# A change to a kernel

A Trainium2 kernel in Tile for eight cores. Each change is traced through the code before it is run; then its result is given, and at the end why.

## The inputs

From the reference program:

~~~python
D_MODEL = 1024
BATCH = 1
SEQ = 256
DEPTH = 4
HEAD_DIM = 64
N_HEADS = D_MODEL // HEAD_DIM
D_FF = 2816
NORM_EPS = 1e-6
N_MIXERS = 3
REL_BUCKETS = 32
REL_MAX_DIST = 1024
QBLK = 128
A_KV_HEADS = 2
A_WINDOW = 128
B_KV_GROUPS = 4
CMP_LEN = 32
CMP_STRIDE = 16
CMP_HIDDEN = 256
SLC_BLK = 64
SLC_TOPK = 16
B_WINDOW = 512
B_QCHUNK = 128
MOBA_BLK = 256
MOBA_TOPK = 3
MOBA_QCHUNK = 64
NEG = -1e30
TINY = 1e-30
A_IN = N_HEADS * HEAD_DIM + 2 * A_KV_HEADS * HEAD_DIM
B_IN = N_HEADS * HEAD_DIM + 6 * B_KV_GROUPS * HEAD_DIM + 3 * N_HEADS
C_IN = 3 * N_HEADS * HEAD_DIM
N_A_LAYERS = (DEPTH + 2) // 3
N_B_LAYERS = (DEPTH + 1) // 3
N_C_LAYERS = DEPTH // 3
kernel_name = "hybrid_swa_nsa_moba_macaron"
_drawn_inputs = setup_float32
def setup_float32(seed: int = 0) -> dict:
    key = jax.random.key(0)
    ks = jax.random.split(key, 16)
    f32 = jnp.float32
    hd = N_HEADS * HEAD_DIM
    def nrm(k, shape, fan_in):
        return jax.random.normal(k, shape, f32) * fan_in ** -0.5
    return {
        "x": jax.random.normal(ks[0], (BATCH, SEQ, D_MODEL), f32),
        "rel_bias": 0.5 * jax.random.normal(ks[1], (REL_BUCKETS, N_HEADS), f32),
        "norm_g": 1.0 + 0.05 * jax.random.normal(ks[2], (DEPTH, 6, D_MODEL), f32),
        "ffn_w_in": nrm(ks[3], (DEPTH, 2, D_MODEL, 2 * D_FF), D_MODEL),
        "ffn_w_out": nrm(ks[4], (DEPTH, 2, D_FF, D_MODEL), D_FF),
        "a_w_in": nrm(ks[5], (N_A_LAYERS, D_MODEL, A_IN), D_MODEL),
        "a_w_out": nrm(ks[6], (N_A_LAYERS, hd, D_MODEL), hd),
        "a_sinks": jax.random.normal(ks[7], (N_A_LAYERS, N_HEADS), f32),
        "b_w_in": nrm(ks[8], (N_B_LAYERS, D_MODEL, B_IN), D_MODEL),
        "b_w_out": nrm(ks[9], (N_B_LAYERS, hd, D_MODEL), hd),
        "b_cmp_pos": 0.5 * jax.random.normal(ks[10], (N_B_LAYERS, 2, CMP_LEN, HEAD_DIM), f32),
        "b_cmp_w1": nrm(ks[11], (N_B_LAYERS, 2, CMP_LEN * HEAD_DIM, CMP_HIDDEN), CMP_LEN * HEAD_DIM),
        "b_cmp_w2": nrm(ks[12], (N_B_LAYERS, 2, CMP_HIDDEN, HEAD_DIM), CMP_HIDDEN),
        "c_w_in": nrm(ks[13], (N_C_LAYERS, D_MODEL, C_IN), D_MODEL),
        "c_w_out": nrm(ks[14], (N_C_LAYERS, hd, D_MODEL), hd),
    }
def setup_float32(seed=0):
    import zlib
    import numpy as np
    out = dict(_drawn_inputs(seed))
    spreads = {}
    factors = {}
    for name, (base, spread) in spreads.items():
        noise = np.random.default_rng([zlib.crc32(name.encode()), seed]).standard_normal(out[name].shape)
        drawn = base * np.exp(spread * noise) if base else spread * noise
        out[name] = __import__('jax').numpy.asarray(drawn.astype(out[name].dtype))
    for name, factor in factors.items():
        out[name] = (out[name] * factor).astype(out[name].dtype)
    return out
def setup_inputs():
    return {k: jnp.asarray(v).astype(jnp.bfloat16) for k, v in setup_float32(0).items()}
~~~

## The kernel

This version passes the check below. Parts that the changes do not touch are left out, as marked.

~~~python
import numpy as np
import ml_dtypes
import concourse.bass as bass
import concourse.tile as tile
from concourse import mybir
BF = mybir.dt.bfloat16
F32 = mybir.dt.float32
I32 = mybir.dt.int32
ACT = mybir.ActivationFunctionType
ALU = mybir.AluOpType
# ... lines 11 to 16 stand in the diff
FC = FF // 8
DEPTH = 4
MAGIC = 1597163007.0
RC0, RC1, RC2 = 1.91755947, -1.33602820, 0.418452658
BUCKET_STARTS = [(i, i) for i in range(17)] + [
    (21, 17), (27, 18), (35, 19), (46, 20), (59, 21), (77, 22), (99, 23),
# ... lines 23 to 32 left out
def _constants():
    ident = np.eye(128, dtype=np.float32)
# ... lines 35 to 41 left out
                onehot[32, col] = NEG
            else:
                onehot[_bucket_of(dist), col] = 1.0
    cmp_mask = np.zeros((128, 32), dtype=np.float32)
    for half in range(2):
        for q in range(128):
# ... lines 48 to 53 stand in the diff
    ones = np.ones((128, 16), dtype=np.float32)
    return np.concatenate([ident, flip, onehot, cmp_mask, eps, ones], axis=1)
def interleave(*streams):
    live = []
    for n, g in enumerate(streams):
        if g is not None:
            t = next(g, None)
            if t is not None:
# ... lines 62 to 67 stand in the diff
        else:
            first[0] = max(t, first[0])
class _Kernel:
    def __init__(self, tc, ins, out):
        self.tc, self.nc, self.ins, self.out = tc, tc.nc, ins, out
# ... lines 73 to 81 left out
    def plan_weights(self):
        ins, pid, W = self.ins, self.pid, self.wpool
        def ffn(i, w):
            t_in = W.tile([128, 8, 2, FC], BF, name="w_in", tag="w_in", bufs=3)
            t_out = W.tile([128, 3, D], BF, name="w_out", tag="w_out", bufs=3)
            src = ins["ffn_w_in"][i, w].rearrange("(k p) (u f) -> p k u f", p=128, u=2)
            srco = ins["ffn_w_out"][i, w]
            jobs = []
            for k in range(8):
                jobs.append((t_in[:, k], src[:, k, :, bass.ds(pid * FC, FC)], 128 * 2 * FC * 2))
            for t in range(3):
                m = min(128, FC - t * 128)
                jobs.append((t_out[0:m, t, :], srco[bass.ds(pid * FC + t * 128, m), :], m * D * 2))
            return (t_in, t_out), jobs
        def wo(name, j):
            t = W.tile([128, D], BF, name="w_mix_out", tag="w_mix_out", bufs=2)
            return t, [(t[:], ins[name][j, bass.ds(pid * 128, 128), :], 128 * D * 2)]
        def cols(t, c0, src, start, n):
            return (t[:, :, c0:c0 + n], src[:, :, bass.ds(start, n)], 1024 * n * 2)
        def mix_a(j):
            t = W.tile([128, 8, 320], BF, name="w_mix", tag="w_mix", bufs=2)
            src = ins["a_w_in"][j].rearrange("(k p) f -> p k f", p=128)
            g = self.nc.s_assert_within(pid >> 2, 0, 1) * 64
            jobs = [
                cols(t, 0, src, pid * 128, 128),
                cols(t, 128, src, g + 1024, 64),
                cols(t, 192, src, g + 1024, 64),
                cols(t, 256, src, g + 1152, 64),
            ]
            o, more = wo("a_w_out", j)
            return (t, o), jobs + more
        def mix_b():
            t = W.tile([128, 8, 776], BF, name="w_mix", tag="w_mix", bufs=2)
            src = ins["b_w_in"][0].rearrange("(k p) f -> p k f", p=128)
            g = self.nc.s_assert_within(pid >> 1, 0, 3) * 64
            jobs = [cols(t, 0, src, pid * 128, 128)]
            c = 128
            for idx in (0, 0, 1, 1, 2, 2, 4, 4, 3, 5):
# ... lines 120 to 125 stand in the diff
                s1 = ins["b_cmp_w1"][0, kv].rearrange("(i p) c -> p i c", p=128)
                for q in range(2):
                    jobs.append((w1[:, kv, q * 8:q * 8 + 8, :], s1[:, q * 8:q * 8 + 8, :], 1024 * 512))
# ... lines 129 to 136 stand in the diff
            jobs = [cols(t, u * 128, src, pid * 128 + u * 1024, 128) for u in range(3)]
            o, more = wo("c_w_out", 0)
            return (t, o), jobs + more
# ... lines 140 to 145 stand in the diff
        self.order = order
        self.next_group = 0
    def next_job(self):
        while not self.queue:
            if self.next_group >= len(self.order):
                return None
            key, make = self.order[self.next_group]
            self.next_group += 1
            tiles, jobs = make()
            self.loaded[key] = tiles
            self.queue = [(key, job) for job in jobs]
        return self.queue.pop(0)
    def pump(self, nbytes, after=None, stop_after=None):
        while nbytes > 0:
            job = self.next_job()
            if job is None:
                return
            key, (dst, src, size) = job
            d = self.nc.sync.dma_start(out=dst, in_=src)
            if after is not None:
                self.sync_dep(d, after)
            nbytes -= size
    def weights(self, key):
        while key not in self.loaded or any(k == key for k, _ in self.queue):
            self.pump(1)
        return self.loaded[key]
# ... lines 172 to 175 left out
    def all_to_all(self, half, src):
        r = self.recv[half]
        sem = self.sem()
        inc = self.cc.remote_dma_broadcast_einops(
            r[:], src, remote_sem=sem, rearrange="R p S f -> S p R f")
        self.cc.wait_inc(sem, inc, acquire=[r[:]])
        return r
    def all_gather(self, half, src):
        g = self.hbuf[half]
        sem = self.sem()
        inc = self.cc.remote_dma_broadcast_einops(
            g[:], src, remote_sem=sem, repeat="R p f -> S p R f")
        self.cc.wait_inc(sem, inc, acquire=[g[:]])
        return g
    def hk(self, half, k):
# ... lines 191 to 194 left out
    def rsqrt_ops(self, v, times):
        S = self.small
# ... lines 197 to 218 left out
        nc.tensor.matmul(v, eps, scale, start=True, stop=False)
# ... lines 220 to 222 left out
    def raw_gather(self, half, i, j):
        nc, S = self.nc, self.small
        x = self.x[half]
        hg = S.tile([128, 8, 16], BF, name="hg")
# ... lines 227 to 231 left out
    def scale_ops(self, half, sq, t_ms, times):
        nc, S = self.nc, self.small
# ... lines 234 to 245 left out
        self.pump(self.slot_bytes, after=last)
    def scale_gather(self, half, r):
        dst = self.rall[half]
        sem = self.sem()
        inc = self.cc.remote_dma_broadcast_einops(dst[:], r[:], remote_sem=sem, repeat="R p f -> S p R f")
# ... lines 251 to 253 left out
    def tail(self, half, i, j, ffn, nxt):
        nc, S = self.nc, self.small
        yield 1.34
        r = self.recv[half]
        ps = self.psum.tile([128, 8, 16], F32, name="ps_y", tag="py", bufs=1)
# ... lines 259 to 279 left out
        nc.vector.scalar_tensor_tensor(t[:], self.yq[1][:].unsqueeze(1).broadcast_to([128, 8, 16]), RC0, u[:],
                                       ALU.add, ALU.mult)
        yield 4.15
        xn = self.xpool.tile([128, 8, 16], F32, name="xn", tag=f"x{half}")
        nc.vector.tensor_tensor(xn[:], t[:], self.x[half][:], ALU.add)
        self.x[half] = xn
        yield 4.5
        if nxt is None:
# ... lines 288 to 290 left out
        yield from self.scale_ops(half, sq, 4.75, (5.1, 5.3, 5.5, 5.7, 5.9, 6.1))
    def send_partial(self, half, ysb):
        self.all_to_all(half, ysb[:].rearrange("p s k t -> p s (k t)"))
    def project(self, half, lhs, rhs, nk, t0, t1):
        nc = self.nc
        yield t0
        banks = [self.psum.tile([128, 4, 128], F32, name="ps_c", tag="pc", bufs=2) for _ in range(2)]
        for t in range(nk):
            if t == nk - 1:
                yield t1
            for k in range(8):
                nc.tensor.matmul(banks[k // 4][:, k % 4, :], lhs(t, k), rhs(t),
                                 start=(t == 0 and k % 4 == 0), stop=(t == nk - 1),
                                 skip_group_check=True)
        ysb = self.work.tile([128, 8, 8, 16], BF, name="ysb")
        out = ysb[:].rearrange("p s k t -> p k s t")
        src = [banks[b][:].rearrange("p k (s t) -> p k s t", s=8) for b in range(2)]
# ... lines 308 to 316 stand in the diff
        nc = self.nc
        w_in, w_out = self.weights(("ffn", i, w))
        aT = self.work.tile([128, 3, 128], BF, name="aT")
        def rows(t):
            return min(128, FC - t * 128)
# ... lines 322 to 326 left out
        def gemm(t, u):
            m = rows(t)
            ps = self.psum.tile([128, 128], F32, name="ps_a", tag="pa", bufs=4)
            banks[t, u] = ps
            for k in range(8):
                nc.tensor.matmul(ps[0:m, :], w_in[:, k, u, t * 128:t * 128 + m], self.hk(half, k),
                                 start=(k == 0), stop=(k == 7))
        def act(t, stage):
            m = rows(t)
            if stage == 0:
                g[t] = self.work.tile([128, 128], F32, name="g")
                nc.vector.tensor_tensor(g[t][0:m], banks[t, 0][0:m], self.rb(half, m), ALU.mult)
            elif stage == 1:
                th[t] = self.work.tile([128, 128], F32, name="th")
                nc.scalar.activation(th[t][0:m], g[t][0:m], ACT.Tanh, scale=0.5)
                if t == 0:
                    nc.scalar.activation(th[t][0:m], th[t][0:m], ACT.Copy, bias=1.0)
# ... lines 344 to 346 left out
            else:
                if t == 0:
                    nc.gpsimd.tensor_tensor(aT[0:m, t, :], th[t][0:m], p[t][0:m], ALU.mult)
                else:
                    nc.vector.scalar_tensor_tensor(aT[0:m, t, :], th[t][0:m], 1.0, p[t][0:m], ALU.add, ALU.mult)
        for t in range(3):
            for u in range(2):
                events.append((mm[t][u], gemm, t, u))
            for stage in range(4):
                events.append((silu[t][stage], act, t, stage))
        out = self.project(
# ... lines 358 to 361 left out
        early = next(out)
        events.append((early, None, 0, 0))
        events.sort(key=lambda e: e[0])
        t_out = None
        for t, fn, x, y in events:
            if t_out is not None and t_out <= t:
                yield t_out
                t_out = next(out)
            yield t
            if fn is None:
                t_out = next(out)
            else:
# ... lines 374 to 379 stand in the diff
        self.nc.vector.tensor_tensor(out, ps, r, ALU.mult)
    def lin_T(self, half, w, c0):
        ps = self.psum.tile([128, 128], F32, name="ps_q", tag="pa", bufs=4)
        for k in range(8):
            self.nc.tensor.matmul(ps[:], w[:, k, c0:c0 + 128], self.hk(half, k), start=(k == 0), stop=(k == 7))
        return ps
    def lin_N(self, half, w, c0, n):
        ps = self.psum.tile([128, 128], F32, name="ps_n", tag="pa", bufs=4)
        for k in range(8):
            self.nc.tensor.matmul(ps[0:n, :], w[:, k, c0:c0 + n], self.hk(half, k), start=(k == 0), stop=(k == 7))
        return ps
    def v_evac(self, half, ps, n):
        vT = self.work.tile([128, 128], BF, name="vT")
        self.scaled(vT[0:n, :], ps[0:n, :], half)
        return vT
    def flipped(self, vT, n):
# ... lines 396 to 443 stand in the diff
        m = min(n, 128)
        pT = self.work.tile([128, 256], BF, name="pT", bufs=6)
        if engine is self.nc.vector:
            engine.tensor_copy(pT[0:m, 0:nk * 128], ps[0:m, :])
# ... lines 448 to 523 stand in the diff
        return qT
# ... lines 525 to 537 stand in the diff
            self.kw = self.kvp.tile([128, 256], BF, name="kTw", tag="kT1")
            self.vN = self.kvp.tile([128, 2, 134], BF, name="vNb", tag="vN")
# ... lines 540 to 706 stand in the diff
        for b in range(2):
            ps = self.psum.tile([16, 4, 128], F32, name="ps_f", tag="py", bufs=1)
            for k in range(4):
                nc.tensor.transpose(ps[:, k, :], self.x[half][:, b * 4 + k, :], self.ident32[:])
            if b == 0:
                nc.vector.tensor_copy(fin[:, 0:512], ps[:].rearrange("p k t -> p (k t)"))
            else:
                nc.scalar.activation(fin[:, 512:1024], ps[:].rearrange("p k t -> p (k t)"), ACT.Copy)
        sem = self.sem()
        dst = self.fin[half]
        inc = self.cc.remote_dma_broadcast_einops(dst[:], fin[:], remote_sem=sem, repeat="R p f -> S (R p) f")
        self.cc.wait_inc(sem, inc, acquire=[dst[:]])
        nc.sync.dma_start(out=self.out[0, half * 128:half * 128 + 128, :], in_=dst[:])
    def setup(self):
        nc, C, ins = self.nc, self.const, self.ins
        pid = self.pid
        xin = C.tile([32, D], BF, name="xin")
# ... lines 724 to 727 left out
        cst = C.tile([128, consts.shape[1]], BF, name="cst")
        nc.scalar.dma_start(out=cst[:], in_=cdram[:, :])
        self.ident = cst[:, 0:128]
        self.flip = cst[:, 128:256]
        onehot = cst[:, 256:1024]
        self.cmask = cst[:, 1024:1056]
# ... lines 734 to 751 left out
        sraw = C.tile([128, 2, 2], BF, name="sraw")
        for j in range(2):
            s = ins["a_sinks"][j:j + 1, bass.ds(pid * 2, 2)]
            nc.sync.dma_start(out=sraw[:, j, :], in_=s.broadcast_to([128, 2]))
        self.pump(3 * 262144 + 400000)
        self.ident32 = C.tile([128, 128], F32, name="ident32")
        nc.vector.tensor_copy(self.ident32[:], self.ident)
        psx = self.psum.tile([128, 8, 32], BF, name="ps_x", tag="pc", bufs=2)
        for k in range(8):
            nc.tensor.transpose(psx[:, k, :], xin[:, k * 128:k * 128 + 128], self.ident[0:32, 0:32])
        self.x = []
        for h in range(2):
            xt = self.xpool.tile([128, 8, 16], F32, name="xn", tag=f"x{h}")
            nc.vector.tensor_copy(xt[:], psx[:, :, h * 16:h * 16 + 16])
            self.x.append(xt)
        psg = self.psum.tile([128, 192], BF, name="ps_g", tag="pc", bufs=2)
        nc.tensor.transpose(psg[:, 0:128], graw[:, 0, :], self.ident)
        nc.tensor.transpose(psg[:, 128:192], graw[0:64, 1, :], self.ident[0:64, 0:64])
        self.gains = C.tile([128, 192], F32, name="gains")
        nc.vector.tensor_copy(self.gains[:], psg[:])
        pre = []
        for h in range(2):
            pre.append(self.raw_gather(h, 0, 0))
        for h in range(2):
            for _ in self.scale_ops(h, pre[h], 0, (0,) * 6):
                pass
        self.gains_h = C.tile([128, 192], F32, name="gains_h")
        nc.scalar.activation(self.gains_h[:], psg[:], ACT.Copy, scale=0.5)
        psp = self.psum.tile([128, 32], BF, name="ps_p", tag="pa", bufs=4)
# ... lines 781 to 790 stand in the diff
            nc.tensor.matmul(pse[:], tab[:], onehot[0:33, v * 384:v * 384 + 384], start=True, stop=True)
            nc.vector.tensor_copy(etile[:, v * 384:v * 384 + 384], pse[:])
        ed = self.dpool.tile([2, 768], BF, name="ed")
        nc.scalar.dma_start(out=ed[:], in_=etile[:])
        biases = []
        for v in range(2):
            b = C.tile([128, 2, 256], BF, name=f"bias{v}")
            base = ed[:, v * 384:v * 384 + 384]
            src = bass.AP(base.tensor, base.offset, [[1, 128], [768, 2], [1, 256]])
            nc.scalar.dma_start(out=b[:], in_=src)
            biases.append(b)
        self.bias_a, self.bias_b = biases
    def run(self):
        tc, nc = self.tc, self.nc
        with (
            tc.sbuf_pool(name="const", bufs=1) as self.const,
            tc.sbuf_pool(name="weights", bufs=1) as self.wpool,
            tc.sbuf_pool(name="work", bufs=3) as self.work,
            tc.sbuf_pool(name="small", bufs=4) as self.small,
            tc.sbuf_pool(name="xs", bufs=2) as self.xpool,
            tc.sbuf_pool(name="kv", bufs=2) as self.kvp,
            tc.psum_pool(name="psum", bufs=1) as self.psum,
# ... lines 813 to 846 left out
~~~

## The check

Each version is built for the chip and then run in the instruction-level simulator with its race detector on. The run must end, and the outputs must be finite and agree with the reference within bounds. A version can fail by a data race, a semaphore race, a deadlock, NaN or inf, wrong values, a read of memory that it has not written, or a refusal by the build. The simulator fills memory that was never written with NaN and refuses most reads of bytes that still belong to an earlier tile. Tile gives a tile its slot at its first write; tiles of one tag take their slots in the order in which the code first writes them, while other ready work may be reordered; a deadlock over slots is found when the kernel is built. The race detector takes semaphore waits and drains, with what follows from them, as order. Queue order serves between TensorE's matmuls and transposes, except in the row-tile case below; on another engine it does not order a compute instruction's write after an earlier compute instruction's read, whatever the distance. It also counts as data races, when nothing orders them, two engines on one PSUM bank and 32-partition quadrant, reads included; two matmuls from different row tiles of one tiling mode into one bank and quadrant; and two Pool instructions in which different Q7 cores both read or both write the same 16 partitions, the cores being counted from each operand's start partition. A wait on an engine's compute instruction covers its earlier compute instructions. Most reads of SBUF or PSUM bytes last written under another tensor's name are refused, padding included.

## Change 1, to the kernel above

~~~diff
--- before.py
+++ after.py
@@ -11,6 +11,7 @@
 AX = mybir.AxisListType
 GROUPS = [list(range(8))]
 NEG = -1e30
+CLAMP = -1e29
 EPS = 1e-6
 D = 1024
 FF = 2816
@@ -48,6 +49,8 @@
             for n in range(15):
                 if n * 16 + 31 > half * 128 + q:
                     cmp_mask[q, half * 16 + n] = NEG
+        for n in range(7 if half == 0 else 15, 16):
+            cmp_mask[:, half * 16 + n] = CLAMP
     eps = np.zeros((128, 128), dtype=np.float32)
     eps[0] = float(np.float32(EPS).astype(ml_dtypes.bfloat16))
     eps[1] = EPS - eps[0]
@@ -62,6 +65,20 @@
                 live.append([t, n, g])
     while live:
         first = min(live, key=lambda e: (e[0], e[1]))
+        t = next(first[2], None)
+        if t is None:
+            live.remove(first)
+        else:
+            first[0] = max(t, first[0])
+def merged(*streams):
+    live = []
+    for n, g in enumerate(streams):
+        t = next(g, None)
+        if t is not None:
+            live.append([t, n, g])
+    while live:
+        first = min(live, key=lambda e: (e[0], e[1]))
+        yield first[0]
         t = next(first[2], None)
         if t is None:
             live.remove(first)
@@ -120,6 +137,10 @@
                 jobs.append(cols(t, c, src, g + 1024 + idx * 256, 64))
                 c += 64
             jobs.append(cols(t, c, src, pid * 6 + 2560, 6))
+            o, more = wo("b_w_out", 0)
+            return (t, o), jobs + more
+        def cmp():
+            jobs = []
             w1 = W.tile([128, 2, 16, 256], BF, name="w_cmp1", tag="w_cmp1", bufs=1)
             w2 = W.tile([128, 2, 2, 2, 64], BF, name="w_cmp2", tag="w_cmp2", bufs=1)
             for kv in range(2):
@@ -129,8 +150,7 @@
                 s2 = ins["b_cmp_w2"][0, kv].rearrange("(h p) c -> p h c", p=128)
                 for dup in range(2):
                     jobs.append((w2[:, kv, :, dup, :], s2, 256 * 128))
-            o, more = wo("b_w_out", 0)
-            return (t, w1, w2, o), jobs + more
+            return (w1, w2), jobs
         def mix_c():
             t = W.tile([128, 8, 384], BF, name="w_mix", tag="w_mix", bufs=2)
             src = ins["c_w_in"][0].rearrange("(k p) f -> p k f", p=128)
@@ -140,6 +160,8 @@
         order = []
         for i in range(DEPTH):
             kind, j = i % 3, i // 3
+            if i == 1:
+                order.append(("cmp", cmp))
             order.append((("ffn", i, 0), lambda i=i: ffn(i, 0)))
             order.append((("mix", i), [lambda j=j: mix_a(j), mix_b, mix_c][kind]))
             order.append((("ffn", i, 1), lambda i=i: ffn(i, 1)))
@@ -308,9 +330,9 @@
         yield t1 + 0.35
         nc.scalar.activation(out[:, 0:4], src[0], ACT.Copy)
         yield t1 + 0.55
-        nc.vector.tensor_copy(out[:, 4:7], src[1][:, 0:3])
-        yield t1 + 0.8
-        nc.scalar.activation(out[:, 7:8], src[1][:, 3:4], ACT.Copy)
+        nc.vector.tensor_copy(out[:, 4:8, 0:6], src[1][:, :, 0:6])
+        yield t1 + 0.6
+        nc.scalar.activation(out[:, 4:8, 6:8], src[1][:, :, 6:8], ACT.Copy)
         yield t1 + 1.0
         self.send_partial(half, ysb)
     def ffn(self, half, i, w):
@@ -374,6 +396,8 @@
                 fn(x, y)
         yield t_out
         yield from out
+        if (i, w) == (1, 0):
+            self.pos_bias(half)
     def scaled(self, out, ps, half, lo=0):
         n = out.shape[0]
         r = self.rall[half][lo:lo + n].rearrange("p r t -> p (r t)")
@@ -396,48 +420,35 @@
         pt = self.psum.tile([128, 128], BF, name="ps_nt", tag="pa", bufs=4)
         self.nc.tensor.transpose(pt[:, 0:n], vT[0:n, :], self.ident[0:n, 0:n])
         return pt[:, 0:n]
-    def scores(self, half, hd, qT, kT, bias):
+    def score_bias(self, half, hd, bias, sink=None):
         nc = self.nc
         nk = half + 1
-        lo = hd * 64
-        ps = self.psum.tile([128, nk * 128], F32, name="ps_s", tag="pc", bufs=2)
-        nc.tensor.matmul(ps[:], qT[lo:lo + 64, :], kT[lo:lo + 64, 0:nk * 128], start=True, stop=False,
-                         skip_group_check=True)
+        ps = self.psum.tile([128, 512], F32, name="ps_s", tag="pc", bufs=2)
         for kt in range(nk):
             off = (half - kt) * 128
             nc.tensor.matmul(ps[:, kt * 128:kt * 128 + 128], bias[:, hd, off:off + 128], self.flip[:],
+                             start=(kt == 0), stop=False, skip_group_check=True)
+        if sink is not None:
+            nc.tensor.matmul(ps[:, nk * 128:nk * 128 + 1], self.ident[:], sink[:, hd:hd + 1],
                              start=False, stop=True, skip_group_check=True)
         return ps
-    def row_max(self, ps, sink=None, clamp=None):
-        nc, S = self.nc, self.small
-        nm = S.tile([128, 1], F32, name="nm", bufs=8)
-        nc.vector.tensor_reduce(nm[:], ps, AX.X, ALU.max, negate=True)
-        if sink is not None:
-            nc.vector.tensor_tensor(nm[:], nm[:], sink[1], ALU.min)
-        if clamp is not None:
-            nc.vector.tensor_scalar(nm[:], nm[:], clamp, None, ALU.min)
-        return nm
-    def exps(self, ps, nm, n, sink=None):
-        nc, S = self.nc, self.small
-        es = None
-        if sink is not None:
-            es = S.tile([128, 1], F32, name="es", bufs=8)
-            nc.scalar.activation(es[:], sink[0], ACT.Exp, bias=nm[:])
-        p = self.work.tile([128, 256], BF, name="p_exp", bufs=6)
-        den = S.tile([128, 1], F32, name="den", bufs=8)
-        nc.scalar.activation(p[:, 0:n], ps, ACT.Exp, bias=nm[:], accum_out=den[:])
-        return p, den, es
-    def diag(self, scale):
-        d = self.work.tile([128, 128], BF, name="diag", bufs=6)
-        self.nc.vector.tensor_scalar(d[:], self.ident[:], scale, None, ALU.mult)
-        return d
-    def transposed(self, p, n, d):
+    def score_add(self, ps, hd, qT, kT, n):
+        lo = hd * 64
+        self.nc.tensor.matmul(ps[:, 0:n], qT[lo:lo + 64, :], kT[lo:lo + 64, 0:n], start=False, stop=True,
+                              skip_group_check=True)
+    def row_max(self, nm, ps):
+        self.nc.vector.tensor_reduce(nm, ps, AX.X, ALU.max, negate=True)
+    def exps(self, ps, nm, den, n):
+        p = self.work.tile([128, 258], BF, name="p_exp", bufs=6)
+        self.nc.scalar.activation(p[:, 0:n], ps[:, 0:n], ACT.Exp, bias=nm, accum_out=den)
+        return p
+    def p_transposed(self, p, n):
         nc = self.nc
         nk = -(-n // 128)
         m = min(n, 128)
-        ps = self.psum.tile([128, nk * 128], F32, name="ps_t", tag="pa", bufs=4)
+        ps = self.psum.tile([128, nk * 128], BF, name="ps_t", tag="pa", bufs=4)
         for kt in range(nk):
-            nc.tensor.matmul(ps[0:m, kt * 128:kt * 128 + 128], p[:, kt * 128:kt * 128 + m], d[:], start=True, stop=True)
+            nc.tensor.transpose(ps[0:m, kt * 128:kt * 128 + 128], p[:, kt * 128:kt * 128 + m], self.ident[:])
         return ps
     def evacuated(self, ps, n, engine):
         nk = -(-n // 128)
@@ -448,76 +459,82 @@
         else:
             engine.activation(pT[0:m, 0:nk * 128], ps[0:m, :], ACT.Copy)
         return pT
-    def inverse(self, den, es):
+    def plain_mixer(self, half, w, wo, nv, vcol, bias, sink=None):
         nc, S = self.nc, self.small
-        rd = S.tile([128, 1], F32, name="rd", bufs=8)
-        if es is not None:
-            nc.vector.tensor_scalar(rd[:], den[:], es[:], 1e-30, ALU.add, ALU.max)
-        else:
-            nc.vector.tensor_scalar(rd[:], den[:], 1e-30, None, ALU.max)
-        nc.vector.reciprocal(rd[:], rd[:])
-        return rd
-    def plain_mixer(self, half, w, wo, nv, vcol, bias, sinks=None):
-        nc = self.nc
         nk = half + 1
         n = nk * 128
+        nx = n if sink is None else n + 1
         yield 0.0
         if half == 0:
             self.kT = self.kvp.tile([128, 256], BF, name="kT", tag="kT0")
             self.vN = self.kvp.tile([128, 2, 134], BF, name="vN", tag="vN")
         kT, vN = self.kT, self.vN
         psq = self.lin_T(half, w, 0)
-        yield 0.45
+        yield 0.5
         psk = self.lin_T(half, w, 128)
-        yield 0.9
+        yield 1.0
         psv = self.lin_N(half, w, 256, nv)
-        yield 1.2
+        yield 1.3
         qT = self.q_evac(half, psq)
-        yield 1.4
+        yield 1.5
         self.scaled(kT[:, half * 128:half * 128 + 128], psk[:], half)
-        yield 1.6
+        sc = [self.score_bias(half, hd, bias, sink) for hd in range(2)]
+        yield 1.7
         vT = self.v_evac(half, psv, nv)
-        yield 1.8
-        sc = [self.scores(half, hd, qT, kT, bias) for hd in range(2)]
-        yield 2.1
+        yield 1.9
+        for hd in range(2):
+            self.score_add(sc[hd], hd, qT, kT, n)
+        nm = S.tile([128, 2], F32, name="nm", bufs=8)
+        den = S.tile([128, 2], F32, name="den", bufs=8)
+        p = []
+        yield 2.2
+        self.row_max(nm[:, 0:1], sc[0][:, 0:nx])
+        yield 2.3
         pvn = self.flipped(vT, nv)
-        sink = [None if sinks is None else (sinks[0][:, hd:hd + 1], sinks[1][:, hd:hd + 1]) for hd in range(2)]
-        nm = []
+        yield 2.55
+        self.row_max(nm[:, 1:2], sc[1][:, 0:nx])
+        yield 2.7
+        p.append(self.exps(sc[0], nm[:, 0:1], den[:, 0:1], nx))
+        yield 3.0
+        p.append(self.exps(sc[1], nm[:, 1:2], den[:, 1:2], nx))
+        yield 3.1
+        nc.scalar.activation(vN[:, half, 0:nv], pvn, ACT.Copy)
+        yield 3.2
+        pts = [self.p_transposed(p[0], n)]
+        yield 3.5
+        pT = [self.evacuated(pts[0], n, nc.vector)]
+        yield 3.6
+        pts.append(self.p_transposed(p[1], n))
+        rd = S.tile([128, 2], F32, name="rd", bufs=8)
+        yield 3.75
+        nc.vector.tensor_scalar(rd[:], den[:], 1e-30, None, ALU.max)
+        yield 3.8
+        pT.append(self.evacuated(pts[1], n, nc.scalar))
+        yield 3.95
+        nc.vector.reciprocal(rd[:], rd[:])
+        po = self.psum.tile([128, 3, 2, 64], F32, name="ps_o", tag="py", bufs=1)
         for hd in range(2):
-            yield 2.15 + 0.3 * hd
-            nm.append(self.row_max(sc[hd][:], sink[hd]))
-        yield 2.5
-        nc.scalar.activation(vN[:, half, 0:nv], pvn, ACT.Copy)
-        pd = []
-        for hd in range(2):
-            yield 2.7 + 0.3 * hd
-            pd.append(self.exps(sc[hd][:], nm[hd], n, sink[hd]))
-        dg = []
-        for hd in range(2):
-            yield 3.15 + 0.3 * hd
-            rd = self.inverse(pd[hd][1], pd[hd][2])
-            yield 3.45 + 0.3 * hd
-            dg.append(self.diag(rd[:]))
-        pT = []
-        pts = []
-        for hd in range(2):
-            yield 3.6 + 0.3 * hd
-            pts.append(self.transposed(pd[hd][0], n, dg[hd]))
-        for hd in range(2):
-            yield 4.0 + 0.3 * hd
-            pT.append(self.evacuated(pts[hd], n, nc.scalar if hd == 0 else nc.vector))
-        po = self.psum.tile([128, 128], F32, name="ps_o", tag="py", bufs=1)
-        for hd in range(2):
-            yield 4.3 + 0.3 * hd
+            yield 3.85 + 0.25 * hd
             for kt in range(nk):
-                nc.tensor.matmul(po[hd * 64:hd * 64 + 64, :], vN[:, kt, vcol(hd):vcol(hd) + 64],
-                                 pT[hd][:, kt * 128:kt * 128 + 128], start=(kt == 0), stop=(kt == nk - 1))
-        yield from self.attn_out(half, po, wo, 4.8)
-    def attn_out(self, half, po, wo, t0):
+                nc.tensor.matmul(po[:, 0, hd, :], pT[hd][:, kt * 128:kt * 128 + 128],
+                                 vN[:, kt, vcol(hd):vcol(hd) + 64], start=(hd == 0 and kt == 0),
+                                 stop=(kt == nk - 1), skip_group_check=True)
+        yield 4.3
+        o = self.work.tile([128, 2, 64], BF, name="o_gated", bufs=6)
+        nc.vector.tensor_tensor(o[:], po[:, 0], rd[:].unsqueeze(2).broadcast_to([128, 2, 64]), ALU.mult)
+        yield 4.6
+        yield from self.attn_out(half, [o], wo, 4.6)
+    def attn_out(self, half, os, wo, t0):
+        nc = self.nc
         yield t0
+        pt = self.psum.tile([128, 128], F32, name="ps_ot", tag="pa", bufs=4)
+        for n, o in enumerate(os):
+            nc.tensor.matmul(pt[:], o[:].rearrange("p h d -> p (h d)"), self.ident[:],
+                             start=(n == 0), stop=(n == len(os) - 1))
+        yield t0 + 0.25
         oT = self.work.tile([128, 128], BF, name="oT")
-        self.nc.vector.tensor_copy(oT[:], po[:])
-        yield from self.project(half, lambda t, k: wo[:, k * 128:k * 128 + 128], lambda t: oT[:], 1, t0 + 0.25, t0 + 0.3)
+        nc.vector.tensor_copy(oT[:], pt[:])
+        yield from self.project(half, lambda t, k: wo[:, k * 128:k * 128 + 128], lambda t: oT[:], 1, t0 + 0.5, t0 + 0.55)
     def q_evac(self, half, ps):
         qT = self.work.tile([128, 128], BF, name="qT")
         self.nc.vector.scalar_tensor_tensor(qT[:], ps[:], 0.125, self.rb(half, 128), ALU.mult, ALU.mult)
@@ -525,13 +542,24 @@
     def mixer_a(self, half, i):
         w, wo = self.weights(("mix", i))
         j = i // 3
-        return self.plain_mixer(half, w, wo, 64, lambda hd: 0, self.bias_a, (self.sink[:, j], self.nsink[:, j]))
+        return self.plain_mixer(half, w, wo, 64, lambda hd: 0, self.bias_a, self.sink[:, j])
     def mixer_c(self, half, i):
         w, wo = self.weights(("mix", i))
         return self.plain_mixer(half, w, wo, 128, lambda hd: hd * 64, self.bias_b)
+    def pos_bias(self, kv):
+        nc = self.nc
+        w1, _ = self.weights("cmp")
+        ps = self.psum.tile([128, 2], F32, name="ps_pb", tag="pa", bufs=4)
+        for hh in range(2):
+            for q in range(16):
+                nc.tensor.matmul(ps[:, hh:hh + 1], w1[:, kv, q, hh * 128:hh * 128 + 128],
+                                 self.posT[:, kv * 16 + q:kv * 16 + q + 1],
+                                 start=(hh == 0 and q == 0), stop=(q == 15), skip_group_check=True)
+        nc.scalar.activation(self.hbias[:, kv], ps[:], ACT.Copy)
     def mixer_b(self, half, i):
         nc, S = self.nc, self.small
-        w, w1, w2, wo = self.weights(("mix", i))
+        w, wo = self.weights(("mix", i))
+        w1, w2 = self.weights("cmp")
         nk = half + 1
         if half == 0:
             self.ks = self.kvp.tile([128, 256], BF, name="kTs", tag="kT0")
@@ -540,167 +568,187 @@
             self.c2 = [self.kvp.tile([128, 260], BF, name=f"c2_{kv}", tag=f"c2_{kv}") for kv in range(2)]
             self.hg = self.kvp.tile([128, 2, 2, 16], BF, name="hg", tag="hg")
             self.kcb = self.kvp.tile([128, 16], BF, name="kcb", tag="kcb")
-            self.hbias = self.kvp.tile([128, 2, 2], F32, name="hbias", tag="hbias")
         ks, kw, vN, c2, hg, kcb = self.ks, self.kw, self.vN, self.c2, self.hg, self.kcb
         h0 = half * 128
         n = nk * 128
         nb, n0 = (7, 0) if half == 0 else (8, 7)
         nn = n0 + nb
-        yield 0.0
-        pkc = self.lin_T(half, w, 128)
-        yield 0.45
-        pvc = self.lin_T(half, w, 256)
-        yield 0.6
-        self.scaled(c2[0][0:64, h0 + 1:h0 + 129], pkc[0:64, :], half)
-        self.scaled(c2[0][64:128, h0:h0 + 128], pkc[64:128, :], half, 64)
-        yield 0.9
-        psq = self.lin_T(half, w, 0)
-        yield 1.1
-        self.scaled(c2[1][0:64, h0 + 1:h0 + 129], pvc[0:64, :], half)
-        self.scaled(c2[1][64:128, h0:h0 + 128], pvc[64:128, :], half, 64)
-        yield 1.4
-        psk = self.lin_T(half, w, 384)
-        yield 1.52
-        qT = self.q_evac(half, psq)
-        yield 1.9
-        if half == 0:
-            stage = [self.work.tile([128, 16, 8], BF, name="cstage", bufs=2) for _ in range(2)]
-            for kv in range(2):
-                cv = c2[kv][:, 1:129].rearrange("p (m i l) -> p i m l", m=8, i=8)
-                nc.gpsimd.tensor_copy(stage[kv][:, :, 7:8], self.posT[:, kv * 16:kv * 16 + 16].unsqueeze(2))
-                nc.gpsimd.tensor_copy(stage[kv][:, 0:8, 0:7], cv[:, :, 0:7, 0])
-                nc.gpsimd.tensor_copy(stage[kv][:, 8:16, 0:7], cv[:, :, 1:8, 0])
-        def crhs(kv, q):
-            if half == 0:
-                return stage[kv][:, q, :]
-            c = 16 * n0 + 2 * q + 1
-            return c2[kv][:, c:c + 113:16]
-        pkw = self.lin_T(half, w, 512)
-        yield 2.3
-        self.scaled(ks[:, h0:h0 + 128], psk[:], half)
-        yield 2.75
-        sc1 = [self.scores(half, hd, qT, ks, self.bias_b) for hd in range(2)]
-        yield 3.0
-        psv = self.lin_N(half, w, 640, 128)
-        yield 3.1
-        self.scaled(kw[:, h0:h0 + 128], pkw[:], half)
-        yield 3.2
-        nm1 = [self.row_max(sc1[hd][:]) for hd in range(2)]
-        yield 3.35
-        psg = self.lin_N(half, w, 768, 6)
-        e1 = []
-        for hd in range(2):
-            yield 3.6 + 0.35 * hd
-            e1.append(self.exps(sc1[hd][:], nm1[hd], n))
-        yield 3.7
-        vT = self.v_evac(half, psv, 128)
-        yield 4.0
-        gT = self.v_evac(half, psg, 6)
-        yield 4.2
-        hps = self.psum.tile([128, 2, 2, 8], F32, name="ps_h", tag="pa", bufs=4)
+        nm = S.tile([128, 6], F32, name="nm6", bufs=2)
+        den = S.tile([128, 6], F32, name="den6", bufs=2)
+        gc = S.tile([128, 6], F32, name="gc6", bufs=2)
+        po = [None]
+        os = []
+        def c2_evac(kv, ps):
+            self.scaled(c2[kv][0:64, h0 + 1:h0 + 129], ps[0:64, :], half)
+            self.scaled(c2[kv][64:128, h0:h0 + 128], ps[64:128, :], half, 64)
         def compress(kv):
+            ps = self.psum.tile([128, 2, 8], F32, name="ps_h", tag="pa", bufs=4)
             for hh in range(2):
                 for q in range(16):
-                    nc.tensor.matmul(hps[:, kv, hh, :], w1[:, kv, q, hh * 128:hh * 128 + 128], crhs(kv, q),
-                                     start=(q == 0), stop=(q == 15))
-        compress(0)
-        yield 5.6
-        sc2 = [self.scores(half, hd, qT, kw, self.bias_b) for hd in range(2)]
-        yield 5.9
-        pvn = self.flipped(vT, 128)
-        pgn = self.flipped(gT, 6)
-        yield 5.95
-        nm2 = [self.row_max(sc2[hd][:]) for hd in range(2)]
-        yield 6.0
-        compress(1)
-        yield 6.3
-        gth = S.tile([128, 6], F32, name="gth")
-        nc.scalar.activation(gth[:], pgn, ACT.Tanh, scale=0.5)
-        yield 6.4
-        nc.vector.tensor_copy(vN[:, half, 0:128], pvn)
-        e2 = [self.exps(sc2[hd][:], nm2[hd], n) for hd in range(2)]
-        def gate(hd, br, e):
-            rd = S.tile([128, 1], F32, name="rd", bufs=8)
-            nc.vector.tensor_scalar(rd[:], e[1][:], 1e-30, 2.0, ALU.max, ALU.mult)
-            nc.vector.reciprocal(rd[:], rd[:])
-            gc = S.tile([128, 1], F32, name="gc", bufs=8)
-            nc.vector.scalar_tensor_tensor(gc[:], gth[:, hd * 3 + br:hd * 3 + br + 1], 1.0, rd[:], ALU.add, ALU.mult)
-            return self.diag(gc[:])
-        yield 6.7
-        dg1 = [gate(hd, 1, e1[hd]) for hd in range(2)]
-        yield 7.6
-        if half == 0:
-            nc.vector.tensor_copy(self.hbias[:], hps[:, :, :, 7])
-        hx = S.tile([128, 2, 2, 8], F32, name="hx")
-        hxv = hx[:].rearrange("p a b n -> p (a b) n")
-        nc.vector.tensor_tensor(hxv, hps[:].rearrange("p a b n -> p (a b) n"),
-                                self.hbias[:].rearrange("p a b -> p (a b)").unsqueeze(2).broadcast_to([128, 4, 8]), ALU.add)
-        yield 7.65
-        pts1 = [self.transposed(e1[hd][0], n, dg1[hd]) for hd in range(2)]
-        yield 7.9
-        h2 = S.tile([128, 32], F32, name="h2")
-        hxf = hx[:].rearrange("p a b n -> p (a b n)")
-        nc.vector.tensor_tensor(h2[:], hxf, hxf, ALU.mult)
-        nc.vector.tensor_scalar(h2[:], h2[:], 0.044715, 1.0, ALU.mult, ALU.add)
-        nc.vector.tensor_tensor(h2[:], h2[:], hxf, ALU.mult)
-        yield 8.0
-        dg2 = [gate(hd, 2, e2[hd]) for hd in range(2)]
-        pT1 = [self.evacuated(pts1[hd], n, nc.scalar) for hd in range(2)]
-        yield 8.3
-        h3 = S.tile([128, 32], F32, name="h3")
-        nc.scalar.activation(h3[:], h2[:], ACT.Tanh, scale=0.7978845608028654)
-        yield 8.35
-        pts2 = [self.transposed(e2[hd][0], n, dg2[hd]) for hd in range(2)]
-        po = self.psum.tile([128, 128], F32, name="ps_o", tag="py", bufs=1)
-        def local(hd, br, pT):
-            for kt in range(nk):
-                nc.tensor.matmul(po[hd * 64:hd * 64 + 64, :], vN[:, kt, (br - 1) * 64:br * 64],
-                                 pT[:, kt * 128:kt * 128 + 128], start=(br == 1 and kt == 0), stop=False,
+                    c = 16 * n0 + 2 * q + 1
+                    nc.tensor.matmul(ps[:, hh, 0:nb], w1[:, kv, q, hh * 128:hh * 128 + 128],
+                                     c2[kv][:, c:c + 16 * nb - 15:16],
+                                     start=(hh == 0 and q == 0), stop=(q == 15), skip_group_check=True)
+            return ps
+        def gelu(kv, ps, t):
+            yield t
+            hx = S.tile([128, 2, 8], F32, name="hx")
+            x = hx[:, :, 0:nb]
+            nc.vector.tensor_tensor(x, ps[:, :, 0:nb], self.hbias[:, kv].unsqueeze(2).broadcast_to([128, 2, nb]), ALU.add)
+            yield t + 0.2
+            h2 = S.tile([128, 2, 8], F32, name="h2")
+            y = h2[:, :, 0:nb]
+            nc.vector.tensor_tensor(y, x, x, ALU.mult)
+            yield t + 0.4
+            nc.vector.tensor_scalar(y, y, 0.044715, 1.0, ALU.mult, ALU.add)
+            yield t + 0.6
+            nc.vector.tensor_tensor(y, y, x, ALU.mult)
+            yield t + 0.8
+            h3 = S.tile([128, 2, 8], F32, name="h3")
+            z = h3[:, :, 0:nb]
+            nc.scalar.activation(z, y, ACT.Tanh, scale=0.7978845608028654)
+            yield t + 1.1
+            nc.vector.scalar_tensor_tensor(hg[:, kv, :, n0:n0 + nb], z, 1.0, x, ALU.add, ALU.mult)
+        def local(br, kT, t, st):
+            yield t
+            sc = [self.score_bias(half, hd, self.bias_b) for hd in range(2)]
+            yield t + 0.3
+            for hd in range(2):
+                self.score_add(sc[hd], hd, qT, kT, n)
+            c = 2 * br
+            yield t + 0.55
+            self.row_max(nm[:, c:c + 1], sc[0][:, 0:n])
+            yield t + 0.9
+            self.row_max(nm[:, c + 1:c + 2], sc[1][:, 0:n])
+            yield t + 1.0
+            p = [self.exps(sc[0], nm[:, c:c + 1], den[:, c:c + 1], n)]
+            yield t + 1.4
+            p.append(self.exps(sc[1], nm[:, c + 1:c + 2], den[:, c + 1:c + 2], n))
+            yield t + 1.5
+            pts = [self.p_transposed(p[0], n)]
+            yield t + 1.8
+            pT = [self.evacuated(pts[0], n, nc.scalar)]
+            yield t + 1.9
+            pts.append(self.p_transposed(p[1], n))
+            yield t + 2.1
+            pT.append(self.evacuated(pts[1], n, nc.scalar))
+            for hd in range(2):
+                yield t + 2.2 + 0.3 * hd
+                if po[0] is None:
+                    po[0] = self.psum.tile([128, 3, 2, 64], F32, name="ps_o", tag="py", bufs=1)
+                for kt in range(nk):
+                    nc.tensor.matmul(po[0][:, br, hd, :], pT[hd][:, kt * 128:kt * 128 + 128],
+                                     vN[:, kt, (br - 1) * 64:br * 64],
+                                     start=(br == 1 and hd == 0 and kt == 0), stop=(kt == nk - 1), skip_group_check=True)
+        def gates(lo, hi, t):
+            yield t
+            g = gc[:, lo:hi]
+            nc.vector.tensor_scalar(g, den[:, lo:hi], 1e-30, 2.0, ALU.max, ALU.mult)
+            yield t + 0.2
+            nc.vector.reciprocal(g, g)
+            yield t + 0.4
+            nc.vector.scalar_tensor_tensor(g, gth[:, lo:hi], 1.0, g, ALU.add, ALU.mult)
+        def gated(br, t):
+            yield t
+            o = self.work.tile([128, 2, 64], BF, name="o_gated", bufs=6)
+            nc.vector.tensor_tensor(o[:], po[0][:, br], gc[:, 2 * br:2 * br + 2].unsqueeze(2).broadcast_to([128, 2, 64]),
+                                    ALU.mult)
+            os.append(o)
+        def first():
+            nonlocal qT, gth
+            yield 0.0
+            if half == 0:
+                nc.gpsimd.memset(kcb[:], 0.0)
+            pkc = self.lin_T(half, w, 128)
+            yield 0.5
+            pvc = self.lin_T(half, w, 256)
+            yield 1.0
+            psq = self.lin_T(half, w, 0)
+            yield 1.3
+            c2_evac(0, pkc)
+            yield 1.6
+            psk = self.lin_T(half, w, 384)
+            yield 1.7
+            qT = self.q_evac(half, psq)
+            yield 1.9
+            c2_evac(1, pvc)
+            yield 2.2
+            hk = compress(0)
+            yield 2.35
+            self.scaled(ks[:, h0:h0 + 128], psk[:], half)
+            yield from merged(second(), gelu(0, hk, 3.2), local(1, ks, 3.1, 0), third(), gates(2, 6, 6.9),
+                              gated(1, 7.5), local(2, kw, 4.65, 1), gated(2, 7.7))
+        def second():
+            nonlocal gth
+            yield 3.05
+            psv = self.lin_N(half, w, 640, 128)
+            yield 3.6
+            vT = self.v_evac(half, psv, 128)
+            yield 3.65
+            hv = compress(1)
+            yield 4.1
+            psg = self.lin_N(half, w, 768, 6)
+            yield 4.5
+            psw = self.lin_T(half, w, 512)
+            yield 4.65
+            pvn = self.flipped(vT, 128)
+            yield 4.7
+            gT = self.v_evac(half, psg, 6)
+            yield 4.9
+            nc.scalar.activation(vN[:, half, 0:128], pvn, ACT.Copy)
+            yield 4.91
+            self.scaled(kw[:, h0:h0 + 128], psw[:], half)
+            yield 5.0
+            pgn = self.flipped(gT, 6)
+            yield 5.25
+            gth = S.tile([128, 6], F32, name="gth")
+            nc.scalar.activation(gth[:].rearrange("p (b h) -> p h b", b=3), pgn.rearrange("p (h b) -> p h b", h=2),
+                                 ACT.Tanh, scale=0.5)
+            yield from gelu(1, hv, 5.0)
+        def third():
+            yield 4.55
+            pk = self.psum.tile([128, 16], F32, name="ps_kc", tag="pa", bufs=4)
+            for hh in range(2):
+                nc.tensor.matmul(pk[:, 0:nb], w2[:, 0, hh].rearrange("p a b -> p (a b)"), hg[:, 0, hh, n0:n0 + nb],
+                                 start=(hh == 0), stop=(hh == 1))
+            yield 4.8
+            nc.scalar.activation(kcb[:, n0:n0 + nb], pk[:, 0:nb], ACT.Copy, scale=0.5)
+            yield 6.2
+            pv = self.psum.tile([128, 64], F32, name="ps_vc", tag="pa", bufs=4)
+            for hh in range(2):
+                nc.tensor.matmul(pv[0:nn, :], hg[:, 1, hh, 0:nn], w2[:, 1, hh, 0, :], start=(hh == 0), stop=(hh == 1))
+            yield 6.3
+            sc = self.psum.tile([128, 2, 16], F32, name="ps_sc", tag="pc", bufs=2)
+            for hd in range(2):
+                nc.tensor.matmul(sc[:, hd, :], self.ident[:], self.cmask[:, half * 16:half * 16 + 16],
+                                 start=(hd == 0), stop=False, skip_group_check=True)
+            for hd in range(2):
+                lo = hd * 64
+                nc.tensor.matmul(sc[:, hd, :], qT[lo:lo + 64, :], kcb[lo:lo + 64, :], start=False, stop=True,
                                  skip_group_check=True)
-        for hd in range(2):
-            local(hd, 1, pT1[hd])
-        yield 8.6
-        nc.vector.scalar_tensor_tensor(
-            hg[:].rearrange("p a b n -> p (a b) n")[:, :, n0:n0 + nb],
-            h3[:].rearrange("p (a n) -> p a n", a=4)[:, :, 0:nb], 1.0, hxv[:, :, 0:nb], ALU.add, ALU.mult)
-        yield 8.8
-        pk = self.psum.tile([128, 16], F32, name="ps_kc", tag="pa", bufs=4)
-        for hh in range(2):
-            nc.tensor.matmul(pk[:, 0:nb], w2[:, 0, hh].rearrange("p a b -> p (a b)"), hg[:, 0, hh, n0:n0 + nb],
-                             start=(hh == 0), stop=(hh == 1))
-        yield 9.0
-        nc.scalar.activation(kcb[:, n0:n0 + nb], pk[:, 0:nb], ACT.Copy, scale=0.5)
-        pT2 = [self.evacuated(pts2[0], n, nc.vector)]
-        pv = self.psum.tile([128, 64], F32, name="ps_vc", tag="pa", bufs=4)
-        for hh in range(2):
-            nc.tensor.matmul(pv[0:nn, :], hg[:, 1, hh, 0:nn], w2[:, 1, hh, 0, :], start=(hh == 0), stop=(hh == 1))
-        pT2.append(self.evacuated(pts2[1], n, nc.vector))
-        yield 9.2
-        sc0 = []
-        for hd in range(2):
-            lo = hd * 64
-            ps = self.psum.tile([128, 16], F32, name="ps_sc", tag="pc", bufs=2)
-            nc.tensor.matmul(ps[:, 0:nn], qT[lo:lo + 64, :], kcb[lo:lo + 64, 0:nn], start=True, stop=False)
-            nc.tensor.matmul(ps[:, 0:nn], self.ident[:], self.cmask[:, half * 16:half * 16 + nn], start=False, stop=True)
-            sc0.append(ps)
-        yield 9.4
-        nm0 = [self.row_max(sc0[hd][:, 0:nn], clamp=1e29) for hd in range(2)]
-        yield 9.5
-        e0 = [self.exps(sc0[hd][:, 0:nn], nm0[hd], nn) for hd in range(2)]
-        vcb = self.work.tile([128, 64], BF, name="vcb")
-        nc.scalar.activation(vcb[0:nn, :], pv[0:nn, :], ACT.Copy, scale=0.5)
-        for hd in range(2):
-            local(hd, 2, pT2[hd])
-        yield 10.0
-        dg0 = [gate(hd, 0, e0[hd]) for hd in range(2)]
-        yield 10.2
-        pts0 = [self.transposed(e0[hd][0], nn, dg0[hd]) for hd in range(2)]
-        pT0 = [self.evacuated(pts0[0], nn, nc.scalar), self.evacuated(pts0[1], nn, nc.vector)]
-        yield 10.6
-        for hd in range(2):
-            nc.tensor.matmul(po[hd * 64:hd * 64 + 64, :], vcb[0:nn, :], pT0[hd][0:nn, 0:128], start=False, stop=True,
-                             skip_group_check=True)
-        yield from self.attn_out(half, po, wo, 10.8)
+            yield 6.35
+            vcb = self.work.tile([128, 64], BF, name="vcb")
+            nc.scalar.activation(vcb[0:nn, :], pv[0:nn, :], ACT.Copy, scale=0.5)
+            yield 6.5
+            self.nc.vector.tensor_reduce(nm[:, 0:2], sc[:], AX.X, ALU.max, negate=True)
+            yield 6.7
+            p = [self.exps(sc[:, hd], nm[:, hd:hd + 1], den[:, hd:hd + 1], nn) for hd in range(2)]
+            yield 7.3
+            pts = self.psum.tile([128, 256], BF, name="ps_t", tag="pa", bufs=4)
+            for hd in range(2):
+                nc.tensor.transpose(pts[0:nn, hd * 128:hd * 128 + 128], p[hd][:, 0:nn], self.ident[:])
+            yield from gates(0, 2, 7.35)
+            yield 7.6
+            pT = self.work.tile([128, 256], BF, name="pT", bufs=6)
+            nc.scalar.activation(pT[0:nn, :], pts[0:nn, :], ACT.Copy)
+            yield 7.95
+            for hd in range(2):
+                nc.tensor.matmul(po[0][:, 0, hd, :], pT[0:nn, hd * 128:hd * 128 + 128], vcb[0:nn, :],
+                                 start=False, stop=True, skip_group_check=True)
+            yield from gated(0, 8.1)
+        qT = gth = None
+        yield from first()
+        yield from self.attn_out(half, os, wo, 8.4)
     def finish(self, half):
         nc = self.nc
         fin = self.work.tile([16, D], BF, name="fin", bufs=2)
@@ -781,10 +829,8 @@
         nc.tensor.transpose(psp[:], praw[:], self.ident[0:32, 0:32])
         self.posT = C.tile([128, 32], BF, name="posT")
         nc.vector.tensor_copy(self.posT[:], psp[:])
-        self.sink = C.tile([128, 2, 2], F32, name="sink")
-        nc.vector.tensor_copy(self.sink[:], sraw[:])
-        self.nsink = C.tile([128, 2, 2], F32, name="nsink")
-        nc.vector.tensor_scalar(self.nsink[:], sraw[:], -1.0, None, ALU.mult)
+        self.sink = sraw
+        self.hbias = C.tile([128, 2, 2], F32, name="hbias")
         etile = C.tile([2, 768], BF, name="etile")
         for v in range(2):
             pse = self.psum.tile([2, 384], F32, name="ps_e", tag="pa", bufs=4)
~~~

### Trace

1. Hunks, in order.
   - `CLAMP = -1e29`; `cmp_mask` columns from 7 (half 0) or 15 (half 1) up to 16 become CLAMP.
   - `merged` is a generator form of `interleave`.
   - The compression weights become their own group `("cmp", cmp)`, with tags `w_cmp1` and `w_cmp2`.
   - `project` splits the second `pc` bank by tokens 0:6 (VectorE) and 6:8 (ScalarE).
   - `ffn(1,0)` ends with `pos_bias(half)`, which writes `hbias[:, kv]` through a `pa` bank.
   - Scores start from the bias, and the sink becomes an extra column of a [128,512] `pc` tile. Transposes use the plain identity, and normalisation moves to `rd`/`gc` after the PV product.
   - `attn_out` transposes through `ps_ot` (`pa`).
   - `mixer_b` becomes merged streams, with one `po` [128,3,2,64] (`py`) and one `ps_sc` [128,2,16] (`pc`) for both heads.
   - Setup keeps `sraw` as `sink` and allocates `hbias`.

2. Mask columns. Half 0 has nn = 7, so columns 7..15 hold -1e29 and the maximum over 16 columns is at least about -1e29. A fully masked row gives exp(-1e30 + 1e29) = 0, den = 0, then max 1e-30. The weights are 0 and finite. For half 1 column 15 does the same. `exps` reads only `ps[:, 0:nn]`, so the clamp column adds nothing to den.

3. `cmp` loader. `weights("cmp")` pumps until its key is loaded and no queued job has it; `order` puts it before `("ffn", 1, 0)`. Both callers come later, so the key is found. The unpacking `(w1, w2)` matches.

4. `project`. `out` is p k s t; `out[:, 4:8, 0:6]` and `out[:, 4:8, 6:8]` cover k 4..7 and s 0..7 completely. VectorE and ScalarE both read bank 1, but Tile serialises two engines on the same bank of one tensor. No byte of `ysb` is left unwritten.

5. Scores. Is the accumulation state right? For half 1: bias kt=0 has start=True and clears the bank's bits, writing columns 0:128. kt=1 overwrites 128:256 where the bits are clear, and the sink overwrites column 256. `score_add` then adds to 0:256, whose bits are set. The row tiles are K=128, then K=64 at row 0 or row 64. Each head has its own `ps_s` tile, so the two 64-row tiles never meet in one bank. The tile is 512 fp32, exactly one bank. `exps` writes up to 257 of 258 columns of `p_exp`; `den` then includes the sink, and PV uses only 0:n.

6. PV. `po[:, 0, hd, :]` has start only for hd=0, kt=0; hd=1 overwrites clear bits at other columns. K=128 throughout, so no row tiles. In `mixer_b`, branch 1 starts, while branches 2 and 0 use disjoint columns. The branch-0 product has K = nn from partition 0. `rd` broadcast [128,2,64] matches `po[:, 0]`. Only one PSUM tensor input is used.

7. `attn_out`: `o.T @ ident` gives [h·d, q], which is the layout `oT` needs. The `ps_ot` chain has a matching start and stop.

8. Compression columns. Half 0: q=15 gives c=31 and reads 31..127 by 16; the upper half is written at 0:128 and the lower at 1:129. Half 1: q=15 gives c=143 and a last column of 255; written up to 255 and 256. Columns are covered. `hg` is 0:7 for half 0, and 7:15 for half 1, and `pv` reads 0:nn. `kcb` is zeroed over its 16 columns before the reads.

9. `hbias`. Half 0 of `mixer_b` reads `hbias[:, 1]` in `gelu(1, hv, 5.0)`, and that slice is written by `pos_bias(1)` at the end of half 1's ffn. Is it traced first? How the two halves are staggered in `run` is left out, so this stays undecided; the verdict does not rest on it.

10. Slots. `pc`: local 1 takes both at 3.1 and its exps end at 4.5; local 2 takes both at 4.65, ending at 6.05; `ps_sc` follows at 6.3. `pa` at 4.6 wants `ps_h` of kv 1, `psg`, `psw`, `pk` and the first `ps_t`: five for four slots. The fifth waits for a reader such as `v_evac` of `psg`, which depends only on tiles already placed. No cycle shows within the printed streams.

11. Compressed scores, `third()` at 6.3. `sc = self.psum.tile([128, 2, 16], ...)` is 128 bytes per partition, one bank for both heads. The mask matmuls are K=128 and write columns 0:16 and 16:32. Then for hd=0, `qT[0:64]` with `kcb[0:64]` writes `sc[:, 0, :]`; for hd=1, `qT[64:128]` with `kcb[64:128]` writes `sc[:, 1, :]`. Both outputs cover partitions 0..127, all four quadrants of that bank.
    Does anything order the pair? They are neighbours on TensorE with no wait. The Trainium skill's PSUM page says that different row tiles may not access one PSUM bank at once, that software must synchronise them, and that a collision is raised even for different columns. The operands start at partitions 0 and 64, so the tile rows are 0 and 64, which the skill's tensor engine page ties to where lhsT/rhs start; such tiles run concurrently. Disjoint columns do not close it.
    Tile gives two TensorE instructions queue order only, which does not serve across row tiles. The removed code allocated a separate `ps_sc` inside the head loop, with `tag="pc", bufs=2`, so its two 64-row products went to two banks. The merged tile loses that separation. This is a PSUM data race, executed in both halves of layer 1.

12. Remaining places. The `gth` reorder to (b h) matches `gc` column 2·br+hd; `gates(2, 6)` at 6.9 follows the last write of `den[:, 2:6]` at about 6.05. `p_transposed` writes bf16 into bf16 PSUM through transposes of even, aligned width, which is legal. `kcb` memset on Pool touches SBUF only. None of these fails.

13. Weighing. The row-tile pair of step 11 is certain on any schedule, since no instruction stands between the two products that orders them. The `hbias` order of step 9 is only possible and rests on unseen lines. No build refusal appears. The race detector is expected to stop the run at `ps_sc` in layer 1.

Verdict before the run: it fails with a data race (chance of passing: 6 in 100).

### Result

The version failed with a data race.

~~~text
concourse.bass_interp.WorkerRaceCondition: Worker process crashed during simulation: 1 (exit code 1), 2 (exit code 1), 3 (exit code 1), 4 (exit code 1), 5 (exit code 1), 6 (exit code 1), 7 (exit code 1), 8 (exit code 1)
Worker 1 raised bass_rust.PsumBankConflict: PSUM bank conflict (core 0): PE WRITE(ps_sc_2046) and the earlier PE WRITE(ps_sc_2046) both use PSUM bank 0, partitions 0-31, and nothing orders them: the earlier instruction is PE instruction #1936 and engine PE is only synchronized with PE instructions through #1920. PSUM collision: two Tensor Engine matmuls from different row tiles (stationary operands at SBUF partitions 0 and 64, tiling mode 64x128) write the same PSUM bank quadrant (partitions 0-127 and 0-127) without ordering. The PE array runs different row tiles of one tiling mode concurrentl [cut]
Prior Instruction I-2049 :  PE Matmult out=[dt.float32@ps_sc_2046_set:[[32, 128], [1, 16]]] in=[dt.bfloat16@kcb_1754_set:[[16, 64], [1, 16]], dt.bfloat16@qT_1806_set:[[128, 64], [1, 128]]] start_tensor_calc=False stop_tensor_calc=True tile_size=(64, 128) tile_position=(0, 0) ldweights=False  layer=timed_kernel
Current Instruction I-2050 :  PE Matmult out=[dt.float32@ps_sc_2046_set+16:[[32, 128], [1, 16]]] in=[dt.bfloat16@kcb_1754_set+1024:[[16, 64], [1, 16]], dt.bfloat16@qT_1806_set+8192:[[128, 64], [1, 128]]] start_tensor_calc=False stop_tensor_calc=True tile_size=(64, 128) tile_position=(64, 0) ldweights=False  update:S[PE_88]+=4 layer=timed_kernel
Prior Instruction Traceback:
File "kernel.py", line 892, in kernel
_Kernel(tc, ins, outs[0]).run()
File "kernel.py", line 888, in run
interleave(main, tail)
File "kernel.py", line 68, in interleave
t = next(first[2], None)
~~~

## Trying a fix

Step 11 found it: I-2049 (`kcb[0:64]`, row tile 0) and I-2050 (`kcb[64:128]`, row tile 64), tiling mode 64x128, write `ps_sc_2046` in PSUM bank 0 at columns 0 and 16, unordered; PE is synchronized only through #1920, before #1936. Separate banks per head remove the overlap.

~~~diff
--- before.py
+++ after.py
@@ -719,11 +719,11 @@
                 nc.tensor.matmul(pv[0:nn, :], hg[:, 1, hh, 0:nn], w2[:, 1, hh, 0, :], start=(hh == 0), stop=(hh == 1))
             yield 6.3
-            sc = self.psum.tile([128, 2, 16], F32, name="ps_sc", tag="pc", bufs=2)
+            sc = [self.psum.tile([128, 16], F32, name="ps_sc", tag="pc", bufs=2) for _ in range(2)]
             for hd in range(2):
-                nc.tensor.matmul(sc[:, hd, :], self.ident[:], self.cmask[:, half * 16:half * 16 + 16],
-                                 start=(hd == 0), stop=False, skip_group_check=True)
+                nc.tensor.matmul(sc[hd][:], self.ident[:], self.cmask[:, half * 16:half * 16 + 16],
+                                 start=True, stop=False, skip_group_check=True)
             for hd in range(2):
                 lo = hd * 64
-                nc.tensor.matmul(sc[:, hd, :], qT[lo:lo + 64, :], kcb[lo:lo + 64, :], start=False, stop=True,
+                nc.tensor.matmul(sc[hd][:], qT[lo:lo + 64, :], kcb[lo:lo + 64, :], start=False, stop=True,
                                  skip_group_check=True)
             yield 6.35
@@ -731,7 +731,8 @@
             nc.scalar.activation(vcb[0:nn, :], pv[0:nn, :], ACT.Copy, scale=0.5)
             yield 6.5
-            self.nc.vector.tensor_reduce(nm[:, 0:2], sc[:], AX.X, ALU.max, negate=True)
+            for hd in range(2):
+                self.row_max(nm[:, hd:hd + 1], sc[hd][:])
             yield 6.7
-            p = [self.exps(sc[:, hd], nm[:, hd:hd + 1], den[:, hd:hd + 1], nn) for hd in range(2)]
+            p = [self.exps(sc[hd], nm[:, hd:hd + 1], den[:, hd:hd + 1], nn) for hd in range(2)]
             yield 7.3
             pts = self.psum.tile([128, 256], BF, name="ps_t", tag="pa", bufs=4)
~~~

Two live `ps_sc` tiles lie in two banks, so the K=64 products no longer meet; each mask matmul starts its own bank. Both `pc` slots are now needed at 6.3, but the second local branch's exps are traced by 6.05 and need nothing later, so no slot cycle shows. The other `ps_s` products already have a tile per head. Left are faults that the stop hid, chiefly in half 1 and later layers, and the left-out stagger of the halves. Chance of passing: 85 in 100.

The patched version passed the check.

The patch cures the fault: each head's K=64 product now writes its own PSUM bank, with no wait added. It gives up the shared two-head `ps_sc` tile and its single `tensor_reduce`, and holds both `pc` slots at 6.3. The run confirms that no slot cycle and no later fault shows in the check; it was not run on a chip.

## Why change 1 failed

The rule that decides the case is that queue order does not serve between TensorE writes from different row tiles of one tiling mode into one bank and quadrant; it stands in the check's own text and in the Trainium skill's PSUM page. The kernel before change 1 allocated a separate `ps_sc` inside its head loop, which kept the two products in different banks.

A chip would be harmed: the skill page reports error 1004 at four or more fp32 columns per matmul from two row tiles in one bank and quadrant, and these write 16.

The trace in hindsight. Step 11 decided it, and it holds.

One detail of step 1 is false: `project` splits the second bank over `s`, eight groups of 16 tokens each, not by tokens 0:6 and 6:8; step 4 names the axis rightly and the verdict does not turn on it. Step 9 rested on left-out lines of `run`, and step 10's slot argument was partly a guess. The failing version was built and reached the simulator, which already rules out a slot deadlock there. The patched version keeps the `hbias` and `pa` lines and passes, so in the simulator neither doubt became a failure.

To carry over. When a change merges per-head PSUM tiles into one, check whether the heads' matmuls take operands from different start partitions with K below 128: disjoint columns of one bank and quadrant do not separate different row tiles of one tiling mode, and without a wait or an explicit drain between them such writes race.
